# A change to a kernel

A Trainium2 kernel in raw Bass. Each change is traced through the code before it is run; then its result is given, and at the end why.

## The inputs

From the reference program:

~~~python
D_MODEL = 1024
BATCH = 1
SEQ = 512
DEPTH = 1
DEC_BATCH = 8
DEC_SEQ = 8
PAST_LEN = 1024
PAGE_SIZE = 128
N_ATT_HEADS = 16
ATT_HEAD_DIM = 64
N_KV_HEADS = 4
GQA = N_ATT_HEADS // N_KV_HEADS
ATT_WIDTH = N_ATT_HEADS * ATT_HEAD_DIM
KV_WIDTH = 2 * N_KV_HEADS * ATT_HEAD_DIM
BLK = 64
N_SEL = 16
WINDOW = 512
N_BRANCH = 3
Q_BLOCK = 128
N_BUCKETS = 32
MAX_DISTANCE = 128
SSD_HEADS = 16
SSD_HEAD_DIM = 64
SSD_INNER = SSD_HEADS * SSD_HEAD_DIM
SSD_GROUPS = 2
SSD_STATE = 128
CONV_W = 4
CONV_DIM = SSD_INNER + 2 * SSD_GROUPS * SSD_STATE
CHUNK = 128
D_MIX = ATT_WIDTH + SSD_INNER
D_FF = 2816
IN_SPLITS = (ATT_WIDTH, KV_WIDTH, KV_WIDTH, KV_WIDTH, N_BRANCH * N_ATT_HEADS, SSD_INNER, CONV_DIM, SSD_HEADS)
D_IN = ATT_WIDTH + 3 * KV_WIDTH + N_BRANCH * N_ATT_HEADS + SSD_INNER + CONV_DIM + SSD_HEADS
EPS = 1e-6
kernel_name = 'hymba_nsa_ssd_macaron_step'
~~~

The reference program's inputs, by name, type and shape:

~~~text
x_prompt: float32 [1, 512, 1024]
x_sample: float32 [8, 8, 1024]
cache_cmp_kv: float32 [1, 80, 128, 4, 2, 64]
cache_slc_kv: float32 [1, 80, 128, 4, 2, 64]
cache_win_kv: float32 [1, 8, 512, 4, 2, 64]
state_ssm: float32 [1, 8, 16, 64, 128]
state_conv: float32 [1, 8, 3, 1536]
page_table: int32 [8, 8]
rel_table: float32 [32, 16]
ffn1_pre: float32 [1, 1024]
ffn1_post: float32 [1, 1024]
ffn1_w_in: float32 [1, 1024, 5632]
ffn1_w_out: float32 [1, 2816, 1024]
mix_pre: float32 [1, 1024]
mix_post: float32 [1, 1024]
w_in: float32 [1, 1024, 5184]
w_out: float32 [1, 2048, 1024]
att_out_norm: float32 [1, 1024]
cmp_pe: float32 [1, 64, 2, 64]
w_cmp: float32 [1, 64, 2, 64, 64]
conv_w: float32 [1, 4, 1536]
conv_b: float32 [1, 1536]
dt_bias: float32 [1, 16]
a_log: float32 [1, 16]
d_skip: float32 [1, 16]
ssd_norm: float32 [1, 1024]
ffn2_pre: float32 [1, 1024]
ffn2_post: float32 [1, 1024]
ffn2_w_in: float32 [1, 1024, 5632]
ffn2_w_out: float32 [1, 2816, 1024]
~~~

## The kernel

This version passes the check below. Parts that the changes do not touch are left out, as marked.

~~~python
from contextlib import ExitStack
import numpy as np
import concourse.bass as bass
from concourse import mybir
F32 = mybir.dt.float32
I32 = mybir.dt.int32
F32R = mybir.dt.float32r
ALU = mybir.AluOpType
ACT = mybir.ActivationFunctionType
AXX = mybir.AxisListType.X
D_MODEL, SEQ, DEC_BATCH, DEC_SEQ, PAST_LEN, PAGE = 1024, 512, 8, 8, 1024, 128
N_HEADS, HD, N_KV, GQA = 16, 64, 4, 4
ATT_WIDTH, KV_WIDTH = 1024, 512
# ... lines 14 to 20 left out
P = 128
NS = DEC_BATCH * DEC_SEQ
T = SEQ + NS
TILES = [(i * P, P) for i in range(SEQ // P)] + [(SEQ, NS)]
KD = D_MODEL // P
KF = D_FF // P
KC_XBC = CONV_DIM // P
# ... lines 28 to 32 left out
XP = XP_S + DEC_BATCH * XP_RUN
# ... lines 34 to 61 left out
    same = r[:, None] // DEC_SEQ == r[None, :] // DEC_SEQ
# ... lines 63 to 73 left out
IDENT, TRI, ONES, BTRI, BONES, GROUP = range(6)
# ... lines 75 to 84 left out
        self.eng, self.sem, self.n, self.base, self.per = eng, sem, 0, None, 0
# ... lines 86 to 97 left out
def build(nc, io, out):
    with ExitStack() as ctx:
# ... lines 100 to 102 left out
        def sem(name, lasting=False):
            s = nc.alloc_semaphore(name)
            if not lasting:
                stage_sems.append(s)
            return s
# ... lines 108 to 111 left out
        xT = sb("xT", [P, KD, T])
        sq6 = sb("sq6", [P, 6, P])
        crow = sb("crow", [P, 3, 16])
        gT = sb("gT", [P, 64])
# ... lines 116 to 119 left out
        rstd, sacc, sqr = norm_rows[:, 0, :], norm_rows[:, 1, :], norm_rows[:, 2:4, :]
# ... lines 121 to 133 left out
        PS = ctx.enter_context(nc.psum_tensor("PS", [P, 8, 512], F32))
        def at(o, *dims):
            n = int(np.prod(dims))
            assert o + n <= AW, (o, n)
            v = arena[:, o:o + n]
            if len(dims) == 1:
                return v
            names = "abcd"[:len(dims)]
            return v.rearrange("p (" + " ".join(names) + ") -> p " + " ".join(names),
                               **{c: d for c, d in zip(names[1:], dims[1:])})
        ident = sq6[:, IDENT, :]
# ... lines 145 to 150 left out
        G1PRE, G1POST, GMPRE, GMPOST, GATT, GSSD, G2PRE, G2POST = range(8)
# ... lines 152 to 196 left out
        def setup(nrm, pages, x, ex):
            LOTS, EIGHT = 2, 8
            NCOL = N_KV * ALL_PAGES + 1
            BY_LOT = N_KV * 4 * EIGHT
# ... lines 201 to 210 left out
            mm = pages.mm
# ... lines 212 to 237 left out
            s_small, s_ch, s_dch, s_xh, s_xl = (sem("su_" + n) for n in ("small", "ch", "dch", "xh", "xl"))
            gain = lambda k: gT[:, 8 * G1PRE + k:8 * G1PRE + k + 1]
            pieces = [(0, 512), (512, 512), (1024, 512), (1536, LEN_R - 1536)]
            with nc.Block() as block:
# ... lines 242 to 310 left out
                def _(pe):
# ... lines 312 to 350 left out
                    for lot in range(LOTS):
                        c0, n = BY_LOT * lot, columns[lot]
# ... lines 353 to 428 left out
        class Split:
            def __init__(self, name, o, *dims, low=None):
                n = int(np.prod(dims))
                if o is None:
                    assert n <= 3 * T
                    high = nc.alloc_sbuf_tensor_at(name + "_h", [P] + list(dims), F32R, offset=rows_at + 4 * T)
                    self.h = high[tuple([slice(None)] * (len(dims) + 1))]
                else:
                    self.h = part(name + "_h", o, *dims, dt=F32R)
                self.l = part(name + "_l", o + n if low is None else low, *dims, dt=F32R)
                self.h_f32 = self.h.bitcast(F32)
        HALF = T // 2
        def both(bank):
            return PS[:, bank:bank + 2, 0:HALF]
        def cut(row):
            return row.rearrange("p (a n) -> p a n", a=2)
# ... lines 445 to 451 left out
        class Norm:
# ... lines 453 to 457 left out
            def square(self, act, k):
                if k >= 3:
                    act.wait_ge(self.acc, k - 2 + self.floored)
                act.activation(self.sqr[:, k % 2, :] if k else self.sacc[:, :], self.src[:, k, :], ACT.Square,
                               scale=D_MODEL ** -0.5).then_inc(self.sq, 1)
# ... lines 463 to 495 left out
        class Tail:
# ... lines 497 to 499 left out
            def scale(self, dve, k):
# ... lines 501 to 542 left out
        class Expansion:
# ... lines 544 to 549 left out
            def load(self, sp, c):
                for side in range(2):
                    sp.dma_start(self.raw[c % 2][side], self.wv[:, :, c * P + side * D_FF:(c + 1) * P + side * D_FF]).then_inc(self.land[c % 2][side], 16)
# ... lines 553 to 562 left out
        def ffn(tag, ex, w_out, pre, post, nrm, x, tail=None, pages=None, beside=None, ahead=None, early=None):
# ... lines 564 to 590 left out
            s_xh, s_xl, s_xg, s_sum, s_th, s_tl = (sem(f"{tag}_{n}") for n in ("xh", "xl", "xg", "xsum", "th", "tl"))
            s_hA, s_lA, s_hR, s_lR, s_hB, s_lB, s_hS, s_lS, s_r = (sem(f"{tag}_{n}") for n in ("wha", "wla", "whr", "wlr", "whb", "wlb", "whs", "wls", "wsum"))
            s_mm, s_c1, s_c7, s_c2, s_ga, s_gb, s_e, s_ha, s_hb, s_gr, s_silu, s_prod, s_hh, s_hl = (
                sem(f"{tag}_{n}") for n in ("mm", "c1", "c7", "c2", "ga", "gb", "e", "ha", "hb", "gr", "silu", "prod", "hh", "hl"))
# ... lines 595 to 603 left out
            with nc.Block() as block:
                @block.sync
                def _(sp):
# ... lines 607 to 637 left out
                    else:
                        for j in range(KD // 2):
                            c0 = 2 * P * j
# ... lines 641 to 686 left out
                def _(pe):
# ... lines 688 to 694 left out
                    def quarter(bank, wh, wl, j, start):
                        xh, xl = x.block(j)
# ... lines 697 to 774 left out
                    if last:
                        post_norm.total(pe)
                        for k in range(KD):
                            pe.wait_ge(left.s_res, k + 1)
# ... lines 779 to 787 left out
                def _(act):
                    def scaled(k):
                        act.activation(x.xg[:, k, :], xT[:, k, :], ACT.Copy, scale=gain(k)).then_inc(s_xg, 1)
                    def round_x(n, j):
                        act.wait_ge(s_sum, n)
                        act.copy(x.block(j)[0], x.sums[j]).then_inc(s_th, 1)
                    def round_A(c):
# ... lines 795 to 797 left out
                        act.copy(wA.h, raw[c % 2][0]).then_inc(s_hA, 1)
                    def round_B(c):
# ... lines 800 to 802 left out
                        act.copy(wB.h, raw[c % 2][1][:, 4:8, :]).then_inc(s_hB, 1)
                    def round_R(c):
                        act.wait_ge(s_r, 4 * c - 2)
                        act.copy(wR.h, sums_R).then_inc(s_hR, 1)
                    def round_S(c):
                        act.wait_ge(s_r, 4 * c)
                        act.copy(wS.h, sums_S).then_inc(s_hS, 1)
                    def keep_first(c):
                        act.wait_ge(s_mm, done(c, P1))
                        act.copy(kept[c % 2][:, 0, :], PS[:, 4 * (c % 2), 0:HALF]).then_inc(s_c1, 1)
                    def keep_seventh(c):
                        act.wait_ge(s_mm, done(c, P7))
                        act.copy(kept[c % 2][:, 1, :], PS[:, 4 * (c % 2) + 2, 0:HALF]).then_inc(s_c7, 1)
                    def keep_second(c):
                        act.wait_ge(s_mm, done(c, P6))
                        act.copy(kept[c % 2][:, 2, :], PS[:, 4 * (c % 2), 0:HALF]).then_inc(s_c2, 1)
# ... lines 819 to 821 left out
                    def round_out(s, m):
# ... lines 823 to 828 left out
                        act.copy(ow[s].h, out_raw[s]).then_inc(o_h[s], 1)
                    def round_h(n):
# ... lines 831 to 833 left out
                        act.copy(hh[:, a:b, :], h[:, a:b, :]).then_inc(s_hh, 1)
# ... lines 835 to 839 left out
                    for k in range(KD):
                        if tail is not None:
                            act.wait_ge(tail.s_res, k + 1)
                            act.activation(x.rows_h(k), cut(xT[:, k, :]), ACT.Copy, scale=gain(k)).then_inc(s_xh, 1)
# ... lines 844 to 889 left out
                    if last:
                        post_norm.take_root(act)
                        for k in range(KD):
                            act.wait_ge(s_turn, k + 1)
                            c0, b = k * P, 2 * (k % 4)
                            act.copy(ynat[:, 0:4, c0:c0 + P], PS[:, b, :].rearrange("p (i n) -> p i n", i=4))
                            act.copy(ynat[0:NS, 4, c0:c0 + P], PS[0:NS, b + 1, 0:P]).then_inc(s_kept, 1)
                            if k % 2:
                                act.wait_ge(s_kept, k + 1)
                                act.dma_start(out["y_prompt"][0, 2 * P:4 * P, c0 - P:c0 + P].rearrange("(i p) n -> p i n", p=P),
                                              ynat[:, 2:4, c0 - P:c0 + P]).then_inc(s_out, 16)
                @block.vector
                def _(dve):
                    def rest_of_rows(k):
                        dve.wait_ge(s_xh, k + 1)
                        dve.scalar_tensor_tensor(x.rows_l(k), cut(xT[:, k, :]), gain(k), x.rows_h_f32(k), ALU.mult, ALU.subtract).then_inc(s_xl, 1)
                    def rest_of_x(n, j):
# ... lines 907 to 911 left out
                        dve.tensor_tensor(x.block(j)[1], x.sums[j], x.block(j)[0].bitcast(F32), ALU.subtract).then_inc(s_tl, 1)
                    def rest_of_A(c):
                        dve.wait_ge(s_hA, c)
                        dve.tensor_tensor(wA.l, raw[c % 2][0], wA.h_f32, ALU.subtract).then_inc(s_lA, 1)
                    def rest_of_B(c):
                        dve.wait_ge(s_hB, c)
                        dve.tensor_tensor(wB.l, raw[c % 2][1][:, 4:8, :], wB.h_f32, ALU.subtract).then_inc(s_lB, 1)
                    def rest_of_R(c):
                        dve.wait_ge(s_hR, c)
                        dve.wait_ge(s_r, 4 * c - 1)
                        dve.tensor_tensor(wR.l, sums_R, wR.h_f32, ALU.subtract).then_inc(s_lR, 1)
                    def rest_of_S(c):
                        dve.wait_ge(s_hS, c)
                        dve.tensor_tensor(wS.l, sums_S, wS.h_f32, ALU.subtract).then_inc(s_lS, 1)
                    def gate_first_half(c):
                        dve.wait_ge(s_c1, c)
                        dve.wait_ge(s_mm, done(c, P2))
                        dve.tensor_tensor(gate[c % 2][:, 0:HALF], kept[c % 2][:, 0, :], PS[:, 4 * (c % 2) + 1, 0:HALF], ALU.add).then_inc(s_ga, 1)
                    def difference(c):
                        dve.wait_ge(s_c7, c)
                        dve.wait_ge(s_mm, done(c, P5))
                        dve.tensor_tensor(part_e[c % 2], PS[:, 4 * (c % 2) + 3, 0:HALF], kept[c % 2][:, 1, :], ALU.subtract).then_inc(s_e, 1)
                    def up_second_half(c):
                        dve.wait_ge(s_e, c)
                        dve.wait_ge(s_c2, c)
                        dve.tensor_tensor(h[:, c, HALF:T], part_e[c % 2], PS[:, 4 * (c % 2), 0:HALF], ALU.add).then_inc(s_hb, 1)
                    def up_first_half(c):
                        dve.wait_ge(s_mm, done(c, Q4))
                        dve.tensor_tensor(h[:, c, 0:HALF], kept[c % 2][:, 2, :], PS[:, 4 * (c % 2) + 2, 0:HALF], ALU.subtract).then_inc(s_ha, 1)
                    def gate_second_half(c):
                        dve.wait_ge(s_mm, done(c, P3))
                        dve.tensor_tensor(gate[c % 2][:, HALF:T], kept[c % 2][:, 2, :], PS[:, 4 * (c % 2) + 3, 0:HALF], ALU.add).then_inc(s_gb, 1)
                    def gate_scaled(c):
                        dve.wait_ge(s_ga, c)
                        dve.wait_ge(s_gb, c)
                        dve.tensor_tensor(gate[c % 2], gate[c % 2], rstd[:, :], ALU.mult).then_inc(s_gr, 1)
# ... lines 948 to 952 left out
                    def rest_of_out(s, m):
# ... lines 954 to 956 left out
                        dve.tensor_tensor(ow[s].l, out_raw[s], ow[s].h_f32, ALU.subtract).then_inc(o_l[s], 1)
                    def rest_of_h(n):
                        a, b, freed = SPREAD[n]
                        dve.wait_ge(s_hh, n + 1)
                        dve.tensor_tensor(hl[:, a:b, :], h[:, a:b, :], hh_f32[:, a:b, :], ALU.subtract).then_inc(s_hl, 1)
                    if tail is None:
                        ex.rest_of_first(dve, 1)
                    else:
                        ex.rest_of_first(dve, 0)
                        tail.scale(dve, 0)
                        for k in range(KD):
                            tail.add(dve, k)
# ... lines 969 to 971 left out
                            if k + 1 < KD:
                                tail.scale(dve, k + 1)
# ... lines 974 to 988 left out
                    dve.tensor_tensor(cut(gate[0]), both(0), cut(rstd[:, :]), ALU.mult).then_inc(s_gr, 1)
                    rest_of_x(3, x.T2)
                    dve.wait_ge(s_silu, 1)
                    dve.scalar_tensor_tensor(cut(h[:, 0, :]), cut(gate[0]), -1.0, both(2), ALU.mult, ALU.mult).then_inc(s_prod, 1)
# ... lines 993 to 1026 left out
                    for m in range(KD):
# ... lines 1028 to 1030 left out
                        if m == 0:
                            dve.tensor_tensor(floor, rstd[:, :], rstd[:, :], ALU.mult).then_inc(s_floor, 1)
# ... lines 1033 to 1035 left out
                        dve.tensor_copy(cut(y[:, m, :]), both(2 * (m % 2))).then_inc(o_ev, 1)
# ... lines 1037 to 1042 left out
                    if last:
                        for k in range(KD):
                            left.scale(dve, k)
# ... lines 1046 to 1049 left out
        O_OT = 0
        O_Q = O_OT + 16 * T
        O_NAT = O_Q + 8 * T
        O_SM = O_NAT + 3 * 5 * 512
        O_Z = O_SM + 5 * 64
        O_U = O_Z + 8 * T
        O_XP = O_U + KC_XBC * T
        O_END = O_XP + KC_XBC * XP
        O_WCMP = O_Z + 5 * ATT_WIDTH + 5 * 48 + 256 + 5 * 2 * SEQ
        oT, qT, nat, gdt = part("mixed", O_OT, 16, T), at(O_Q, 8, T), at(O_NAT, 3, 5, 512), at(O_SM, 5, 64)
        zT, xp = at(O_Z, 8, T), at(O_XP, KC_XBC, XP)
        uT = xp[:, :, 0:T]
        dtv = at(-(-O_END // 8) * 8 + 2 * KD * P + 8, 7, 80)
# ... lines 1063 to 1069 left out
        class Narrow:
            NP, WP = 6, KV_WIDTH // 2
            def __init__(self):
                self.first = part("mk_raw_first", A_FIRST, KD, self.WP)
                self.s_first = sem("mk_first")
                self.kvr = [part(f"mk_raw{s}", O_U + s * KD * self.WP, KD, self.WP) for s in range(2)]
                self.smw = at(O_U + KD * T, KD, 64)
                self.land = [sem(f"mk_w{s}") for s in range(2)]
                self.s_sw = sem("mk_sw")
            def load(self, sp, p):
                sp.dma_start(self.kvr[p % 2], w_in[:, :, COL_KV + p * self.WP:COL_KV + (p + 1) * self.WP]).then_inc(self.land[p % 2], 16)
            def load_early(self, sp):
                sp.dma_start(self.first, w_in[:, :, COL_KV:COL_KV + self.WP]).then_inc(self.s_first, 16)
            def load_first(self, sp):
# ... lines 1084 to 1097 stand in the diff
            def load_q(sp, pair, g):
                for e in range(2):
# ... lines 1100 to 1109 stand in the diff
            s_pad, s_in = sem("mq_pad"), sem("mq_in")
            stn = at(O_Z, CONV_DIM)[0:24, :]
            s_tt, s_tc = sem("mq_tt"), sem("mq_tc")
            rows = at(O_U + 4 * KD * P, CONV_DIM)[0:27, :]
            cv = [at(O_U + 4 * KD * P + CONV_DIM + XP * j, XP) for j in range(2)]
            last = norm_rows[:, 1, 0:27 * KC_XBC].rearrange("p (k n) -> p k n", k=KC_XBC)
            s_cv, s_u, s_last, s_lt, s_row = (sem("cv_" + n) for n in ("taps", "silu", "last", "t", "row"))
            NX, NZ = KC_XBC // 2, SSD_INNER // P // 2
            s_dch, s_ach, s_sp = sem("dt_dch"), sem("dt_ach"), sem("dt_l")
# ... lines 1119 to 1132 stand in the diff
                            sdst = [out["s_cmp_kv"], out["s_slc_kv"]][br]
                            sp.dma_start(sdst.rearrange("a b t h c d -> (a b t) (h c d)"), nat[0:NS, br, 4, :]).then_inc(s_out, 16)
                        else:
                            for b in range(DEC_BATCH):
                                sp.dma_start(out["s_win_kv"][0, b, WINDOW - DEC_SEQ:WINDOW].rearrange("t h c d -> t (h c d)"),
                                               nat[b * 8:b * 8 + 8, 2, 4, :]).then_inc(s_out, 16)
                    outs[0] += 3 + 2 + 8 + DEC_BATCH
                    with nc.allow_non_contiguous_dma(reason="rows of 256 bytes"):
                        with sp.Fori(1, GQA) as g:
                            for pair in range(2):
                                sp.wait_ge(s_l[pair], g)
# ... lines 1144 to 1155 left out
                def _(pool):
                    for i in range(NX):
                        for s in range(2):
                            pool.wait_ge(q_ev[s], GQA + i + 1)
                        k = slice(2 * i, 2 * i + 2)
# ... lines 1161 to 1165 left out
                def _(pe):
                    tail.post.total(pe)
                    pe.wait_ge(s_wl, 1)
                    for k in range(KD):
                        pe.wait_ge(s_xl, k + 1)
                        for i in range(4):
                            for j, (x, y) in enumerate(PASSES(kvw[0])):
                                m = pe.matmul(PS[:, i, 0:WP], x[:, k, i * P:(i + 1) * P], y[:, k, :], start=(k == 0 and j == 0),
                                              stop=(k == KD - 1 and j == 2))
                            if k == KD - 1:
                                m.then_inc(mm, 1)
# ... lines 1177 to 1213 stand in the diff
                            m = product(pe, 2 * s, q_ws[s], k, xh, k, k == 0, k == KD - 1)
                        m.then_inc(q_mm[s], 1)
                    for g in turns(pe, True, GQA):
                        for s in range(2):
                            chunk(s, g)
                    pe.wait_ge(s_in, 16)
                    for k in range(KC_XBC):
                        m = pe.transpose(PS[:, 7, k * 24:(k + 1) * 24], stn[:, k * P:(k + 1) * P], ident[0:24, 0:24])
                    m.then_inc(s_tt, 1)
                    with pe.Fori(0, NX) as i:
                        for s in range(2):
                            chunk(s, i + GQA)
                    for i in range(NZ):
                        for s in range(2):
                            chunk(s, i + GQA + NX)
                        if i == 1:
                            pe.wait_ge(s_last, 2 * NX)
                            for k in range(KC_XBC):
                                m = pe.transpose(PS[0:27, 4 + k // 4, (k % 4) * P:(k % 4 + 1) * P], last[:, k, :], ident)
                            m.then_inc(s_lt, 1)
                @block.scalar
# ... lines 1235 to 1245 stand in the diff
                        if not (known(n) and n == 0):
                            act.wait_ge(q_mm[s], n)
                        act.copy(q_ws[s].h, raw[s]).then_inc(s_h[s], 1)
                    round_piece(0)
                    tail.post.prime(act, 2)
                    tail.post.take_root(act)
                    for k in range(KD):
# ... lines 1253 to 1278 stand in the diff
                            round_chunk(s, g, land_q[s], (g + 1) * 32)
                    def silu(k):
                        act.wait_ge(s_cv, 8 * (k // 2) + 7 + k % 2)
                        act.wait_ge(s_last, 2 * (k // 2) + 2)
                        c = cv[k % 2]
                        act.activation(uT[:, k, 0:SEQ], c[:, 0:SEQ], ACT.Silu)
                        act.activation(uT[:, k, SEQ:T].rearrange("p (b t) -> p b t", t=DEC_SEQ),
                                       c[:, XP_S:XP].rearrange("p (b r) -> p b r", r=XP_RUN)[:, :, 0:DEC_SEQ],
                                       ACT.Silu).then_inc(s_u, 1)
                    for i in range(NX + NZ):
                        if i == 1:
                            act.wait_ge(s_sp, 1)
                            act.activation(dtv[:, 2, :], dtv[:, 1, :], ACT.Exp, scale=-1.0).then_inc(s_ach, 1)
                            act.wait_ge(s_sp, 2)
                            act.activation(dtv[:, 4, :], dtv[:, 3, :], ACT.Ln).then_inc(s_ach, 1)
                        for s in range(2):
                            round_chunk(s, i + GQA, q_land[s], (i + 1) * 16)
                            if i > NX:
                                act.wait_ge(q_ev[s], i + GQA)
                                row = zT[:, 2 * (i - NX - 1) + s, :]
                                act.activation(row, row, ACT.Silu)
# ... lines 1300 to 1306 left out
                def _(dve):
                    def rest_of_x(k):
                        dve.wait_ge(s_xh, k + 1)
                        dve.scalar_tensor_tensor(xh.l[:, k, :], xT[:, k, :], gain(k), xh.h_f32[:, k, :], ALU.mult, ALU.subtract).then_inc(s_xl, 1)
                    def rest_of_piece(p):
                        dve.wait_ge(s_wh, p + 1)
                        dve.tensor_tensor(kvw[p % 2].l, kvr[p % 2] if p else narrow.first, kvw[p % 2].h_f32, ALU.subtract).then_inc(s_wl, 1)
                    rest_of_piece(0)
                    tail.scale(dve, 0)
                    for k in range(KD):
                        tail.add(dve, k)
# ... lines 1318 to 1334 stand in the diff
                    for s in range(2):
                        rest_of_chunk(s, 0)
                    dve.memset(xp[:, :, 0:PAD], 0.0).then_inc(s_pad, 1)
                    with dve.Fori(0, GQA) as g:
                        for s in range(2):
                            rest_of_chunk(s, g + 1)
                            dve.wait_ge(q_mm[s], g + 1)
                            row = qT[:, bass.ds(4 * s + g, 1), :].rearrange("p a n -> p (a n)")
                            dve.scalar_tensor_tensor(cut(row), both(2 * s), SCALE, cut(rstd[:, :]), ALU.mult, ALU.mult).then_inc(q_ev[s], 1)
                    dve.wait_ge(s_tt, 1)
                    runs = xp[:, :, XP_S:XP].rearrange("p k (b r) -> p k b r", r=XP_RUN)
# ... lines 1346 to 1348 left out
                    def xbc(i, s):
                        dve.wait_ge(q_mm[s], i + GQA + 1)
                        row = xp[:, 2 * i + s, :]
                        rest = SEQ - HALF
                        dve.tensor_tensor(row[:, PAD:PAD + HALF], PS[:, 2 * s, 0:HALF], rstd[:, 0:HALF], ALU.mult)
                        dve.tensor_tensor(row[:, PAD + HALF:XP_S], PS[:, 2 * s + 1, 0:rest], rstd[:, HALF:SEQ], ALU.mult)
                        dve.tensor_tensor(row[:, XP_S:XP].rearrange("p (b r) -> p b r", r=XP_RUN)[:, :, PAD:XP_RUN],
                                          PS[:, 2 * s + 1, rest:HALF].rearrange("p (b r) -> p b r", r=DEC_SEQ),
                                          rstd[:, SEQ:T].rearrange("p (b r) -> p b r", r=DEC_SEQ), ALU.mult).then_inc(q_ev[s], 1)
# ... lines 1358 to 1374 left out
                    sm = gdt[:, :, 48:64]
                    v = lambda k: dtv[:, k, :].rearrange("p (c h) -> p c h", c=len(TILES))
                    per_head = lambda k: small[:, k:k + 1, :].to_broadcast([P, len(TILES), 16])
                    ch.link(dve.memset(gdt[64:P, 4, :], 0.0))
# ... lines 1379 to 1398 left out
                    for i in range(NZ):
                        for s in range(2):
# ... lines 1401 to 1403 left out
                            dve.tensor_tensor(cut(zT[:, 2 * i + s, :]), both(2 * s), cut(rstd[:, :]), ALU.mult).then_inc(q_ev[s], 1)
# ... lines 1405 to 1412 left out
        def ssd():
            STEPS = [len(TILES) - 1] + list(range(len(TILES) - 1))
            NSTEP, NCH = len(STEPS), len(STEPS) - 1
            o = O_U
# ... lines 1417 to 1422 left out
            cbs = [at(o + 6656, 2, P), at(-(-O_END // 8) * 8 + 2952, 2, P)]
            o = -(-O_END // 8) * 8
            ecs = at(o, 8, P)
            yt = at(o + 1024, 4, P)
            neg_s = part("ss_neg_s", o + 1536, 4, NS, dt=F32R)
# ... lines 1428 to 1437 left out
            yos = low[:, 512:1024].rearrange("p (k n) -> p k n", n=NS)
            ysn = high[:, 0:512]
            ecs_s = high[:, 512:1024].rearrange("p (k n) -> p k n", n=NS)
            la8 = [low[:, 1024:1152], high[:, 1024:1152]]
            xe_s = [nat[64:P, g, 4, :].rearrange("p (h d) -> p h d", d=HD) for g in range(2)]
            bn_s, bm = nat[64:P, 2, 4, 0:256], nat[64:P, 2, 4, 256:512]
            SEQ_B = [b + 4 * e for b in range(4) for e in range(2)]
            RING, uses = (3, 4, 5), [("cb", 0)]
            for i, c in enumerate(STEPS):
# ... lines 1447 to 1461 left out
            at_use = {u: r for r, u in enumerate(uses)}
            names = ("con", "la8", "xs", "mix", "cb", "mixr", "xdt", "csd", "te", "e", "d", "gate", "yd", "yr", "yoff", "xe", "dec", "st", "sup",
# ... lines 1464 to 1479 left out
            def span(i):
                t0, n = TILES[STEPS[i]]
                return t0, n, BTRI if i == 0 else TRI, BONES if i == 0 else ONES
            with nc.Block() as block:
# ... lines 1484 to 1499 left out
                def _(pool):
                    def spread(i):
# ... lines 1502 to 1504 left out
                        pool.tensor_copy(la8[i % 2].rearrange("p (r h) -> p r h", h=16),
                                         dtv[:, 6, 16 * c:16 * c + 16].unsqueeze(1).to_broadcast([P, 8, 16])).then_inc(S["la8"], 1)
                    for i in range(2):
                        spread(i)
                    for i, c in enumerate(STEPS):
                        t0, n, tri, one = span(i)
# ... lines 1511 to 1527 left out
                def _(pe):
# ... lines 1529 to 1532 left out
                    def natural(i):
                        t0, n, tri, one = span(i)
# ... lines 1535 to 1538 left out
                        m.then_inc(S["xs"], 1)
# ... lines 1540 to 1553 left out
                    def decays(i):
                        t0, n, tri, one = span(i)
# ... lines 1556 to 1573 left out
                    def diagonal(i):
                        t0, n, tri, one = span(i)
# ... lines 1576 to 1609 left out
                    for i, c in enumerate(STEPS):
                        t0, n, tri, one = span(i)
# ... lines 1612 to 1662 left out
                def _(act):
                    def heads(kind, x, n):
                        return PS[:, bank(kind, x), :].rearrange("p (a n) -> p a n", a=4)[:, :, 0:n]
                    def natural(i):
                        t0, n, tri, one = span(i)
# ... lines 1668 to 1676 left out
                    def products(i):
                        t0, n, tri, one = span(i)
# ... lines 1679 to 1683 left out
                    def ends(i):
                        t0, n, tri, one = span(i)
# ... lines 1686 to 1693 left out
                    def decays(i):
                        t0, n, tri, one = span(i)
# ... lines 1696 to 1739 left out
                def _(dve):
                    ch = Chain(dve, S["dch"])
                    def natural(i):
                        t0, n, tri, one = span(i)
# ... lines 1744 to 1758 left out
                    def gates(i):
                        t0, n, tri, one = span(i)
# ... lines 1761 to 1766 left out
                    def picked(nb):
                        b, e = SEQ_B[nb], nb % 2
                        dve.wait_ge(S["tr"], nb + 1)
                        for g in range(2):
                            c0 = 32 * g + 8 * (b % 4)
# ... lines 1772 to 1785 left out
                    for i, c in enumerate(STEPS):
                        t0, n, tri, one = span(i)
# ... lines 1788 to 1855 left out
        def kt_transposes(pe, bank, rows, row0=0):
            for h in range(N_KV):
                c0 = h * P - (HD if h % 2 else 0)
# ... lines 1859 to 1879 left out
        def attend_prompt():
# ... lines 1881 to 1925 left out
            NT = len(tiles)
# ... lines 1927 to 1936 left out
            with nc.Block() as block:
# ... lines 1938 to 1967 left out
                def _(pe):
# ... lines 1969 to 2008 left out
                    def turned_scores(two):
# ... lines 2010 to 2012 left out
                        for i in range(2 * two, 2 * two + 2):
                            for a in range(2):
                                c0 = (2 * (i % 2) + a) * P
# ... lines 2016 to 2229 left out
                def _(dve):
# ... lines 2231 to 2253 left out
                    def finish(G):
                        kv, br, i = groups[G]
                        gates = sg[:, i, 12 * kv:12 * kv + 12].rearrange("p (g r) -> p r g", r=3)[:, 1 + br, :]
# ... lines 2257 to 2383 left out
        class MixerOutWeights:
# ... lines 2385 to 2390 left out
            def load(self, sp, q):
                m, h = self.order[q]
                sp.dma_start(self.raw[q % 2], self.wv[:, self.KA * h:self.KA * h + self.KA, m * P:(m + 1) * P]).then_inc(self.land[q % 2], 16)
        mo_first = MixerOutWeights()
        s_og = [sem(f"sb_og{k}", True) for k in range(2)]
        def attend_sample():
# ... lines 2397 to 2443 left out
            with nc.Block() as block:
# ... lines 2445 to 2500 left out
                def _(pe):
# ... lines 2502 to 2534 left out
                    def values(b):
# ... lines 2536 to 2538 left out
                        for g, cols in enumerate([(0, 4), (SM // P, 4), (SM // P + 4, 4), (SN // P, 1)]):
                            free("p", b, g)
                            for j in range(cols[1]):
                                c0 = (cols[0] + j) * P
# ... lines 2543 to 2637 left out
                def _(dve):
# ... lines 2639 to 2647 left out
                    for p in range(2):
                        for e in range(2):
                            src = qT[64 * e:64 * e + 64, 4 * p:4 * p + 4, SEQ:T].rearrange("p g (b t) -> p g b t", t=DEC_SEQ)
                            c0 = (2 * p + e) * 32
# ... lines 2652 to 2743 left out
        def mixer_out(ahead):
# ... lines 2745 to 2747 left out
            raw, land, wv, order = mo_first.raw, mo_first.land, mo_first.wv, mo_first.order
# ... lines 2749 to 2757 left out
            tail = Tail("mo", y, GMPOST, nrm)
            turned = [(q, i) for q in range(2) for i in range(len(TILES))]
            def rows_of(u, dst):
                q, i = turned[u]
                t0, n = TILES[i]
                return dst[:, 4 * q:4 * q + 4, t0:t0 + n], PS[:, 6 + u % 2, :].rearrange("p (j n) -> p j n", j=4)[:, :, 0:n]
            with nc.Block() as block:
# ... lines 2765 to 2776 left out
                def _(pe):
                    def turn(u):
                        q, i = turned[u]
                        t0, n = TILES[i]
# ... lines 2781 to 2803 left out
                def _(act):
                    def round_piece(q):
                        act.wait_ge(land[q % 2], 16 * (q // 2 + 1))
                        if q >= 2:
                            act.wait_ge(S["mm"], q - 1)
                        act.copy(ws[q % 2].h, raw[q % 2]).then_inc(S["sh"], 1)
# ... lines 2810 to 2812 left out
                    def length(i):
                        t0, n = TILES[i]
# ... lines 2815 to 2844 left out
                def _(dve):
# ... lines 2846 to 2851 left out
                            dve.tensor_tensor(x.l[:, KA + k, :], oT[:, KA + k, :], x.h_f32[:, KA + k, :], ALU.subtract).then_inc(S["xl"], 1)
                    def scale(i):
                        t0, n = TILES[i]
# ... lines 2855 to 2883 left out
                            dve.tensor_copy(cut(y[:, m, :]), both(2 * (m % 3))).then_inc(S["ev"], 1)
# ... lines 2885 to 2893 left out
        tail = ffn("f1", f1_weights, io["ffn1_w_out"].rearrange("a k n -> (a k) n"), G1PRE, G1POST, f1_norm, rows, pages=pages, beside=copies,
# ... lines 2895 to 2903 left out
        tail = mixer_out(f2_weights.load_first)
# ... lines 2905 to 2914 left out
def kernel(**inputs):
# ... lines 2916 to 2925 left out
    for name, a in arrays.items():
        io[name[3:]] = nc.dram_tensor(name, a.shape, _mybir.dt.from_np(a.dtype), kind="ExternalInput").ap()
# ... lines 2928 to 2931 left out
~~~

## The check

Each version is built for the chip and then run in the instruction-level simulator with its race detector on. The run must end, and the outputs must be finite and agree with the reference within bounds. A version can fail by a data race, a semaphore race, a deadlock, NaN or inf, wrong values, a read of memory that it has not written, or a refusal by the build. The simulator fills memory that was never written with NaN and refuses most reads of bytes that still belong to an earlier tile.

## Change 1, to the kernel above

~~~diff
--- before.py
+++ after.py
@@ -1084,14 +1084,15 @@
                 with nc.allow_non_contiguous_dma(reason="the narrow columns of gates and dt"):
                     sp.dma_start(self.smw[:, :, 0:48], w_in[:, :, COL_GATES:COL_GATES + 48]).then_inc(self.s_sw, 16)
                     sp.dma_start(self.smw[:, :, 48:64], w_in[:, :, COL_DT:COL_DT + 16]).then_inc(self.s_sw, 16)
+                self.load(sp, 0)
                 self.load(sp, 1)
-                self.load(sp, 2)
         def mixer_in(narrow, nrm, tail):
             NP, WP = narrow.NP, narrow.WP
             kvr, smw, land, s_sw = narrow.kvr, narrow.smw, narrow.land, narrow.s_sw
             kvw = [Split(f"mk_w{s}", o, KD, WP) for s, o in enumerate((O_Q, O_Z))]
             gates = at(O_U + KD * T + KD * 64, T)
-            sw = Split("mk_sw", O_U + KD * T + KD * 64 + T, KD, 64)
+            sw = at(O_U + KD * T + KD * 64 + T, KD, 64)
+            xs = at(-(-O_END // 8) * 8 + 2 * KD * P + 8 + 560, KD, NS)
             rtok = at(O_U + KD * T + KD * 64 + T + 2 * KD * 64, 8)
             raw = [part(f"mq_raw{s}", -(-O_END // 8) * 8 + s * KD * P, KD, P) for s in range(2)]
             land_q = [sem(f"mq_land_q{s}") for s in range(2)]
@@ -1100,10 +1101,13 @@
                     sp.dma_start(raw[pair][:, :, 64 * e:64 * e + 64],
                                  w_in[:, :, bass.ds((8 * pair + 4 * e + g) * 64, 64)]).then_inc(land_q[pair], 16)
             xh = Split("mk_x", O_OT, KD, T)
-            s_xh, s_xl, s_rt, s_rtc, s_swh, s_swl = (sem("mk_" + n) for n in ("xh", "xl", "rt", "rtc", "swh", "swl"))
+            s_xh, s_xl, s_rt, s_rtc, s_swl = (sem("mk_" + n) for n in ("xh", "xl", "rt", "rtc", "swl"))
             mm, ev, s_wh, s_wl, s_mm2, s_ev2 = (sem("mk_" + n) for n in ("mm", "ev", "wh", "wl", "mm2", "ev2"))
-            NT = len(TILES)
+            PER_TWO = 9
+            EARLY = 2 * P
             PASSES = lambda w: [(xh.h, w.h), (xh.h, w.l), (xh.l, w.h)]
+            def used(p):
+                return PER_TWO * (p // 2) + (PER_TWO if p % 2 else 5)
             gain = lambda k: gT[:, 8 * GMPRE + k:8 * GMPRE + k + 1]
             q_ws = [Split(f"mq_w{s}", O_U + 2 * s * KD * P, KD, P) for s in range(2)]
             q_land, s_h, s_l, q_mm, q_ev = ([sem(f"mq_{n}{s}") for s in range(2)] for n in ("land", "wh", "wl", "mm", "ev"))
@@ -1119,14 +1123,16 @@
             with nc.Block() as block:
                 @block.sync
                 def _(sp):
-                    for p in range(3, NP):
+                    for p in range(2, NP):
                         sp.wait_ge(s_wl, p - 1)
+                        sp.wait_ge(mm, PER_TWO * ((p - 2) // 2) + 5)
                         narrow.load(sp, p)
                     with nc.allow_non_contiguous_dma(reason="rows of 256 bytes"):
                         for pair in range(2):
                             load_q(sp, pair, 0)
                     for br in range(3):
-                        sp.wait_ge(ev, 2 * NT * (br + 1))
+                        sp.wait_ge(ev, PER_TWO * (br + 1))
+                        sp.wait_ge(s_ev2, 5 + br)
                         pdst = [out["p_cmp_kv"], out["p_slc_kv"], out["p_win_kv"]][br]
                         sp.dma_start(pdst.rearrange("a b (i p) h c d -> p (a b i) (h c d)", p=P), nat[:, br, 0:4, :]).then_inc(s_out, 16)
                         if br < 2:
@@ -1177,37 +1183,48 @@
                         nrm.total_part(pe, k, 4)
                     pe.wait_ge(s_swl, 1)
                     for k in range(KD):
-                        for j, (x, y) in enumerate(PASSES(sw)):
-                            for half in range(2):
-                                m = pe.matmul(PS[0:64, 6 + half, 0:HALF], y[:, k, :], x[:, k, half * HALF:(half + 1) * HALF],
-                                              start=(k == 0 and j == 0), stop=(k == KD - 1 and j == 2))
+                        for half, (t0, t1) in enumerate([(0, EARLY), (EARLY, T)]):
+                            m = pe.matmul(PS[64 * half:64 * half + 64, 6 + half, 0:t1 - t0], sw[:, k, :], xT[:, k, t0:t1],
+                                          start=(k == 0), stop=(k == KD - 1))
                     m.then_inc(s_mm2, 1)
                     pe.wait_ge(nrm.root, 2)
                     for i, (t0, n) in enumerate(TILES):
                         m = pe.matmul(PS[0:n, 5, i:i + 1], rstd[:, t0:t0 + n], ident[:, 0:1], start=True, stop=True)
                     m.then_inc(s_rt, 1)
-                    u = 0
-                    for p in range(NP):
+                    def prompt_rows(p, u):
                         pe.wait_ge(s_wl, p + 1)
-                        for i, (t0, n) in enumerate(TILES):
-                            if u >= 4:
-                                pe.wait_ge(ev, u - 3)
-                                bank = PS[0:n, u % 4, 0:WP]
-                                for k in range(KD):
-                                    for j, (x, y) in enumerate(PASSES(kvw[p % 2])):
-                                        m = pe.matmul(bank, x[:, k, t0:t0 + n], y[:, k, :], start=(k == 0 and j == 0),
-                                                      stop=(k == KD - 1 and j == 2))
-                                m.then_inc(mm, 1)
-                            u += 1
+                        for i in range(4):
+                            pe.wait_ge(ev, u + i - 3)
+                            for k in range(KD):
+                                for j, (x, y) in enumerate(PASSES(kvw[p % 2])):
+                                    m = pe.matmul(PS[:, (u + i) % 4, 0:WP], x[:, k, i * P:(i + 1) * P], y[:, k, :],
+                                                  start=(k == 0 and j == 0), stop=(k == KD - 1 and j == 2))
+                            m.then_inc(mm, 1)
+                    def sample_rows(p, u):
+                        for e in range(2):
+                            pe.wait_ge(land[e], 16 * (p // 2 + 1))
+                        pe.wait_ge(s_swl, 2)
+                        pe.wait_ge(ev, u - 3)
+                        for k in range(KD):
+                            for e, w in enumerate(kvr):
+                                m = pe.matmul(PS[64 * e:64 * e + 64, u % 4, 0:WP], xs[:, k, :], w[:, k, :], start=(k == 0), stop=(k == KD - 1))
+                        m.then_inc(mm, 1)
+                    for p in range(0, NP, 2):
+                        u = PER_TWO * (p // 2)
+                        if p:
+                            prompt_rows(p, u)
+                        sample_rows(p, u + 4)
                         if p == 0:
-                            pe.wait_ge(s_ev2, 1)
+                            pe.wait_ge(s_ev2, 2)
                             for i, (t0, n) in enumerate(TILES):
-                                m = pe.transpose(PS[0:n, 6, i * 64:(i + 1) * 64], gates[0:64, t0:t0 + n], ident[0:64, 0:64])
+                                r = slice(0, 64) if t0 < EARLY else slice(64, P)
+                                m = pe.transpose(PS[0:n, 6, i * 64:(i + 1) * 64], gates[r, t0:t0 + n], ident[r, r])
                             m.then_inc(s_mm2, 1)
+                        prompt_rows(p + 1, u + 5)
                     def chunk(s, n):
                         pe.wait_ge(s_l[s], n + 1)
                         if known(n) and n == 0:
-                            pe.wait_ge(ev, NT * NP)
+                            pe.wait_ge(ev, PER_TWO * NP // 2)
                         if not (known(n) and n == 0):
                             pe.wait_ge(q_ev[s], n)
                         for k in range(KD):
@@ -1235,11 +1252,11 @@
                 def _(act):
                     def round_piece(p):
                         if p:
-                            act.wait_ge(land[p % 2], 16 * ((p + 1) // 2))
+                            act.wait_ge(land[p % 2], 16 * (p // 2 + 1))
                         else:
                             act.wait_ge(narrow.s_first, 16)
                         if p >= 2:
-                            act.wait_ge(mm, NT * (p - 1))
+                            act.wait_ge(mm, used(p - 2))
                         act.copy(kvw[p % 2].h, kvr[p % 2] if p else narrow.first).then_inc(s_wh, 1)
                     def round_chunk(s, n, land_sem, value):
                         act.wait_ge(land_sem, value)
@@ -1253,26 +1270,34 @@
                         act.wait_ge(tail.s_res, k + 1)
                         act.activation(xh.h[:, k, :], xT[:, k, :], ACT.Copy, scale=gain(k)).then_inc(s_xh, 1)
                         nrm.square_alone(act, k)
-                    act.wait_ge(s_sw, 32)
-                    act.copy(sw.h, smw).then_inc(s_swh, 1)
                     nrm.take_root(act, 4, KD)
                     round_piece(1)
                     act.wait_ge(s_rt, 1)
                     act.copy(rtok[:, 0:4], PS[:, 5, 0:4]).then_inc(s_rtc, 1)
                     act.copy(rtok[0:NS, 4:5], PS[0:NS, 5, 4:5]).then_inc(s_rtc, 1)
                     act.wait_ge(s_rtc, 2)
-                    for p in range(NP):
-                        for i, (t0, n) in enumerate(TILES):
-                            u = NT * p + i
-                            act.wait_ge(mm, u + 1)
-                            c0 = WP * (p % 2)
-                            act.activation(nat[0:n, p // 2, i, c0:c0 + WP], PS[0:n, u % 4, 0:WP], ACT.Copy, scale=rtok[0:n, i:i + 1]).then_inc(ev, 1)
+                    def keep_prompt(p, u):
+                        c0 = WP * (p % 2)
+                        for i in range(4):
+                            act.wait_ge(mm, u + i + 1)
+                            act.activation(nat[:, p // 2, i, c0:c0 + WP], PS[:, (u + i) % 4, 0:WP], ACT.Copy, scale=rtok[:, i:i + 1]).then_inc(ev, 1)
+                    def keep_samples(p, u):
+                        act.wait_ge(mm, u + 1)
+                        act.activation(nat[0:NS, p // 2, 4, 0:WP], PS[0:NS, u % 4, 0:WP], ACT.Copy, scale=rtok[0:NS, 4:5])
+                        act.copy(nat[0:NS, p // 2, 4, WP:2 * WP], PS[64:64 + NS, u % 4, 0:WP]).then_inc(ev, 1)
+                    for p in range(0, NP, 2):
+                        u = PER_TWO * (p // 2)
+                        keep_prompt(p, u)
+                        keep_samples(p, u + 4)
                         if p + 2 < NP:
                             round_piece(p + 2)
-                        if p == NP - 2:
+                        else:
                             act.wait_ge(s_wl, NP)
                             for s in range(2):
                                 round_chunk(s, 0, land_q[s], 32)
+                        keep_prompt(p + 1, u + 5)
+                        if p + 3 < NP:
+                            round_piece(p + 3)
                     act.dma_start(stn, io["state_conv"].rearrange("a b w n -> (a b w) n")).then_inc(s_in, 16)
                     with act.Fori(1, GQA) as g:
                         for s in range(2):
@@ -1318,17 +1343,28 @@
                         if k + 1 < KD:
                             tail.scale(dve, k + 1)
                         rest_of_x(k)
-                    dve.wait_ge(s_swh, 1)
-                    dve.tensor_tensor(sw.l, smw, sw.h_f32, ALU.subtract).then_inc(s_swl, 1)
+                    gains = gT[:, 8 * GMPRE:8 * GMPRE + 8].unsqueeze(2).to_broadcast([P, KD, NS])
+                    dve.wait_ge(s_sw, 32)
+                    dve.tensor_tensor(sw, smw, gains, ALU.mult).then_inc(s_swl, 1)
+                    dve.wait_ge(tail.s_res, KD)
+                    dve.tensor_tensor(xs, xT[:, :, SEQ:T], gains, ALU.mult).then_inc(s_swl, 1)
                     rest_of_piece(1)
                     dve.wait_ge(s_mm2, 1)
                     dve.wait_ge(nrm.root, 2)
-                    dve.tensor_tensor(cut(gates[0:64, :]), both(6)[0:64], cut(rstd[0:64, :]), ALU.mult).then_inc(s_ev2, 1)
+                    dve.tensor_tensor(gates[0:64, 0:EARLY], PS[0:64, 6, 0:EARLY], rstd[0:64, 0:EARLY], ALU.mult).then_inc(s_ev2, 1)
+                    dve.tensor_tensor(gates[64:P, EARLY:T], PS[64:P, 7, 0:T - EARLY], rstd[64:P, EARLY:T], ALU.mult).then_inc(s_ev2, 1)
                     dve.wait_ge(s_mm2, 2)
                     dve.tensor_copy(gdt[:, 0:4, :], PS[:, 6, 0:256].rearrange("p (i n) -> p i n", i=4)).then_inc(s_ev2, 1)
                     dve.tensor_copy(gdt[0:NS, 4, :], PS[0:NS, 6, 256:320]).then_inc(s_ev2, 1)
+                    def second_samples(br):
+                        dve.wait_ge(ev, PER_TWO * br + 5)
+                        row = nat[0:NS, br, 4, WP:2 * WP]
+                        dve.tensor_scalar(row, row, rtok[0:NS, 4:5], None, ALU.mult).then_inc(s_ev2, 1)
                     for p in range(2, NP):
+                        if p % 2 == 0:
+                            second_samples(p // 2 - 1)
                         rest_of_piece(p)
+                    second_samples(2)
                     def rest_of_chunk(s, n):
                         dve.wait_ge(s_h[s], n + 1)
                         dve.tensor_tensor(q_ws[s].l, raw[s], q_ws[s].h_f32, ALU.subtract).then_inc(s_l[s], 1)
~~~

### Trace

1. Hunks in order.
 - `load_first`: pieces 0 and 1 go to `kvr[0]`, `kvr[1]` (was 1 and 2).
 - `sw` becomes plain F32; new `xs` [KD, 64] after `dtv`; `s_swh` is gone; `PER_TWO = 9`, `EARLY = 256`, `used(p)`.
 - Sync: loads 2 to 5 with an added `mm` wait; the output DMAs wait on `ev` and `s_ev2`.
 - PE: gates in single fp32 products to banks 6 (partitions 0-63) and 7 (64-127); `prompt_rows`, `sample_rows`; transposes from two row halves; chunk wait 27.
 - ACT: `keep_prompt`, `keep_samples`, moved roundings.
 - DVE: `sw`, `xs`, two gate products, `second_samples`.

2. Are the landing counts right? `land[0]` carries pieces 0, 2, 4 and `land[1]` carries 1, 3, 5, so piece p lands at `16 * (p // 2 + 1)`, the value used by ACT and PE. Piece 0 is also in `narrow.first`, used by its rounding. Could increments of two loads fill one wait? Load 2 is issued after `mm >= 5`, and load 3 also after `s_wl >= 2`; the waits for 16 have passed by then. Loads 4 and 5 follow `mm >= 14`, after the PE's waits for 32, and s_wl 3 and 4, after ACT's. No mixed count remains.

3. Are raw pieces overwritten too soon? Load 2 replaces `kvr[0]`, read by `sample_rows(0, 4)`, which makes `mm` 5. Load 3 replaces `kvr[1]`, read by that product and by DVE (`s_wl` 2). Load 4 needs `s_wl` 3 and `mm` 14; load 5 needs `s_wl` 4 and `mm` 14, the sample product of the middle pair. `q_ws` also covers `kvr`: ACT writes it after `keep_samples(4, 22)`, hence `mm >= 23`, and after `s_wl >= 6`. All readers are finished.

4. Banks and PE counts. The early pass fills banks 0-3 and gives `mm` 4. First pair: samples at u=4, bank 0, wait `ev >= 1`; prompt rows u=5..8, banks 1,2,3,0, waits 2,3,4,5. Middle pair: u=9..12, banks 1,2,3,0, waits 6..9; samples u=13, bank 1, wait 10; then u=14..17, waits 11..14. Last pair: u=18..21, samples 22 (bank 2, wait 19), then 23..26. Each bank was emptied exactly four units before. The totals are 27, and `PER_TWO * NP // 2` is 54 // 2 = 27.

5. Split rewrites. `used(0)=5`, `used(1)=9`, `used(2)=14`, `used(3)=18`. The pieces' last prompt products end at mm 4, 9, 13, 18, so each wait covers its reader. Product order and ACT order match: prompt even, samples, prompt odd.

6. Is there a cycle? ACT reaches `round_piece(2)` after unit 4; load 2 needs only `s_wl` 1 and `mm` 5. DVE's `second_samples(0)` needs `ev` 5, already given, before `rest_of_piece(2)`. PE needs `s_wl` 2 for piece 1, whose rounding stands before ACT's keep loop. In the middle, `round_piece(4)` follows unit 13, and load 4 needs `mm` 14. `second_samples(1)` needs `ev` 14, issued before that rounding. Load 5 needs `s_wl` 4, obtained from `round_piece(3)` before ACT enters the middle pair. At the end ACT waits `s_wl` 6, and piece 5 was rounded at the end of the previous pair. `second_samples(2)` needs `ev` 23, already given. No cycle appears.

7. Gate arithmetic. `sw` is weight times gain and the moving operand is raw `xT`, then times `rstd`: the same product as before. Half widths are 256 and 320, both within a bank. PE has already passed the `s_xl` waits, which follow every residual add. The removed ACT copy took `s_sw >= 32` with it, but DVE now waits that itself. `gains` expands `gT` columns 16 to 23 to [128, 8, 64], the shape of both `smw` and `xT[:, :, 512:576]`.

8. Sample arithmetic. `kvr[0]` gives columns 0-255 on partitions 0-63, and `kvr[1]` gives 256-511 on 64-127. Do the two starts clear each other? The Trainium skill's PSUM page makes the cleared region bank × written quadrants; these are disjoint quadrants. The second half is copied unscaled to `nat`, then multiplied on DVE by `rtok` after `ev >= 9br + 5`. ACT waited `s_rtc` 2 before that, so `rtok` is written.

9. Output counts. `s_ev2` gets 1, 2 from the gate products, 3, 4 from `gdt`, and 5, 6, 7 from `second_samples`. Sync waits `5 + br` together with `ev` 9, 18, 27. PE now waits 2 before transposing over bank 6. Any use of `s_ev2` in the omitted later lines is not visible.

10. Space of `xs`. With base b = round8(O_END): `raw` covers b..b+2048, `dtv` b+2056..b+2616, `xs` b+2616..b+3128. `ssd` already forms `cbs` up to b+3208, so the bound assertion holds. If `narrow.first` or the tail's `y` lay there, DVE has read both before writing `xs`, and ACT's rounding of the first piece is earlier through `s_wh`. `A_FIRST` and other unseen users remain unknown. PE reads `xs` only after `s_swl >= 2`.

11. Operand rules. `gates[r, ...]` and `ident[r, r]` both start at partition 64 for the upper half; the identity block is correct. PSUM partitions 64-127 copied to SBUF 0-63 by ACT start on quadrant boundaries. Writes are fp32. The default dtype of `part` stands in an omitted line; here the raw pieces are the plain form beside explicit `dt=F32R` ones.

12. Do the transposes collide? Tiles 0 and 1 use rows 0-63, tiles 2 to 4 rows 64-127, all into bank 6 at disjoint columns with no wait between. The Trainium skill's PSUM page warns that TensorE writes from different row tiles into one bank × quadrant can collide on silicon, though matmuls complete in program order. The bytes are disjoint and on one queue, so no byte race follows; whether the simulator's detector models row-tile collisions is not shown. This is the one real exposure.

13. Weighing. Every semaphore count, buffer turn and product closes. The riskiest new access is the read of raw `kvr` by `sample_rows`, closed by `sp.wait_ge(mm, PER_TWO * ((p - 2) // 2) + 5)`. The row-tile switch in bank 6 is the leading possible failure, as a bank conflict, followed by an unseen neighbour of `xs`. The forecast is a pass.

Verdict before the run: it passes the check (chance of passing: 77 in 100).

### Result

The version failed with a data race.

~~~text
PsumBankConflict: PSUM bank conflict (core 0): PE WRITE(PS) and the earlier PE WRITE(PS) both use PSUM bank 6, partitions 0-31, and nothing orders them: the earlier instruction is PE instruction #3673 and engine PE is only synchronized with PE instructions through #3655. PSUM collision: two Tensor Engine matmuls from different row tiles (stationary operands at SBUF partitions 0 and 64, tiling mode 64x128) write the same PSUM bank quadrant (partitions 0-127 and 0-127) without ordering. The PE array runs different row tiles of one tiling mode concurrently; on trn2 this is NRT error 1004 (PSUM_COLLISION) at 4 or more fp32 columns per matmul and silently wrong sums at 1-2 columns.
Prior Instruction I-6203 :  PE Matmult out=[dt.float32@PS_set+3136:[[4096, 128], [1, 64]]] in=[dt.float32@sq6_set:[[768, 64], [1, 64]], dt.float32@arena_set+31680:[[43800, 64], [1, 128]]] start_tensor_calc=True stop_tensor_calc=True is_transpose=True tile_size=(64, 128) tile_position=(0, 0) 
Current Instruction I-6204 :  PE Matmult out=[dt.float32@PS_set+3200:[[4096, 128], [1, 64]]] in=[dt.float32@sq6_set+49216:[[768, 64], [1, 64]], dt.float32@arena_set+2835008:[[43800, 64], [1, 128]]] start_tensor_calc=True stop_tensor_calc=True is_transpose=True tile_size=(64, 128) tile_position=(64, 0) 
~~~

## Trying a fix

Step 12 found it. PE instruction I-6203 is tile 1's transpose (`PS_set+3136`, row 0); I-6204 is tile 2's (`PS_set+3200`, row 64), both in bank 6. The slice `r` sets it off. Upper-row transposes need another bank; 7 is already emptied at `s_ev2` 2.

~~~diff
--- before.py
+++ after.py
@@ -1219,5 +1219,5 @@
                             for i, (t0, n) in enumerate(TILES):
                                 r = slice(0, 64) if t0 < EARLY else slice(64, P)
-                                m = pe.transpose(PS[0:n, 6, i * 64:(i + 1) * 64], gates[r, t0:t0 + n], ident[r, r])
+                                m = pe.transpose(PS[0:n, 6 if t0 < EARLY else 7, i * 64:(i + 1) * 64], gates[r, t0:t0 + n], ident[r, r])
                             m.then_inc(s_mm2, 1)
                         prompt_rows(p + 1, u + 5)
@@ -1355,6 +1355,7 @@
                     dve.tensor_tensor(gates[64:P, EARLY:T], PS[64:P, 7, 0:T - EARLY], rstd[64:P, EARLY:T], ALU.mult).then_inc(s_ev2, 1)
                     dve.wait_ge(s_mm2, 2)
-                    dve.tensor_copy(gdt[:, 0:4, :], PS[:, 6, 0:256].rearrange("p (i n) -> p i n", i=4)).then_inc(s_ev2, 1)
-                    dve.tensor_copy(gdt[0:NS, 4, :], PS[0:NS, 6, 256:320]).then_inc(s_ev2, 1)
+                    dve.tensor_copy(gdt[:, 0:2, :], PS[:, 6, 0:128].rearrange("p (i n) -> p i n", i=2))
+                    dve.tensor_copy(gdt[:, 2:4, :], PS[:, 7, 128:256].rearrange("p (i n) -> p i n", i=2)).then_inc(s_ev2, 1)
+                    dve.tensor_copy(gdt[0:NS, 4, :], PS[0:NS, 7, 256:320]).then_inc(s_ev2, 1)
                     def second_samples(br):
                         dve.wait_ge(ev, PER_TWO * br + 5)
~~~

Each bank now takes one row tile, and the `s_ev2` wait for 2 orders the transposes after both gate products. The extra copy carries no increment, so `s_ev2` still ends at 7. PE next writes bank 7 for `stn`, after `s_wl` waits that follow the copies. The remaining risks are a left-out wait on `s_ev2` and an unseen neighbour of `xs`; a pass is more likely. Chance of passing: 82 in 100.

The patched version passed the check.

The pass confirms that the conflict is gone and that `s_ev2` at 7 and the split copies fit together; the patched version was not run on a chip. The patch cures the fault: a bank of its own for each row tile needs no order between the two. It keeps all of the change, at the price of one more DVE copy and of bank 7 for the upper tiles. The printed lines show no other place to mend.

## Why change 1 failed

The deciding rule is on the Trainium skill's PSUM page: different row tiles of one tiling mode must not write one bank × quadrant unordered, and disjoint columns do not help. Before the change every transpose read `gates[0:64, t0:t0 + n]`, a single row tile.

A chip would meet this fault: each transpose writes 64 fp32 columns, and both the message and that page give error 1004 from 4 columns up (not run).

The trace in hindsight. Step 12 found the exact place, then went wrong in weighing it. It wrote "The bytes are disjoint and on one queue, so no byte race follows", and treated the detector's reach as unknown. It set the program order of matmuls against the collision. Program order is no defence here: collisions go by bank × quadrant, not by address, and software must order different row tiles of one tiling mode that write one bank × quadrant.

The check counts such a bank conflict as a data race. The printed lines sufficed: row starts 0 and 64, bank 6 for every `i`, 64 columns, no wait inside the loop. No schedule of the other engines orders the two, yet step 13 called `sample_rows` the riskiest access, called the collision the leading possible failure and still forecast a pass.

Step 11 approved `gates[r, ...]` and `ident[r, r]` as operands without asking which row tile `r` selects. The counts of steps 4, 5 and 9 hold, and the patched version keeps all three.

To carry over. When a change makes some small transposes or matmuls of a group start at other SBUF partitions, so that they use different row tiles, list row tile, bank and quadrant for each pair. Writes from two different row tiles of one tiling mode into one bank × quadrant with no ordering are a fault even when their columns are disjoint and both run on TensorE.
